# A change to a kernel

A Trainium2 kernel in raw Bass. Each change is traced through the code before it is run; then its result is given, and at the end why.

## The inputs

From the reference program:

~~~python
D_MODEL = 1024
BATCH = 1
SEQ = 1024
DEPTH = 1
CTX_LEN = 256
GRID_W = 64
GDN_HEADS = 4
GDN_DK = 128
GDN_DV = 128
GDN_CONV = 5
GDN_CHUNK = 64
DIFF_HEADS = 4
DIFF_DK = 64
DIFF_DV = 2 * DIFF_DK
Q_BLOCK = 128
ROPE_THETA = 10000.0
D_MIX = GDN_HEADS * GDN_DV + DIFF_HEADS * DIFF_DV
GDN_QK = GDN_HEADS * GDN_DK
GDN_QKV = 2 * GDN_QK + GDN_HEADS * GDN_DV
GDN_Z = GDN_HEADS * GDN_DV
GDN_GATES = 2 * GDN_HEADS
GDN_COLS = GDN_QKV + GDN_Z + 2 * GDN_GATES
DIFF_QK = DIFF_HEADS * 2 * DIFF_DK
DIFF_COLS = 2 * DIFF_QK + DIFF_HEADS * DIFF_DV
IN_COLS = GDN_COLS + DIFF_COLS
MOE_GROUPS = 4
EXPERTS_PER_GROUP = 8
N_EXPERTS = MOE_GROUPS * EXPERTS_PER_GROUP
TOPK_IN_GROUP = 2
D_EXPERT = 512
EXPERT_BLOCK = 128
LN_EPS = 1e-5
NORM_EPS = 1e-6
kernel_name = 'hybrid_gdn_diffattn_hmoe_block'
~~~

The reference program's inputs, by name, type and shape:

~~~text
x: float32 [1, 1024, 1024]
c: float32 [1, 1024]
ctx: float32 [1, 256, 1024]
c_ctx: float32 [1024]
w_ada: float32 [1, 1024, 6144]
b_ada: float32 [1, 6144]
w_in: float32 [1, 1024, 3600]
conv_w: float32 [1, 5, 1536]
gdn_a_log: float32 [1, 2, 4]
gdn_dt_bias: float32 [1, 2, 4]
gdn_norm_w: float32 [1, 128]
diff_lambda: float32 [1, 4, 64]
diff_norm_w: float32 [1, 128]
w_out: float32 [1, 1024, 1024]
ln1_g: float32 [1, 1024]
ln1_b: float32 [1, 1024]
w_router_group: float32 [1, 1024, 4]
b_router_group: float32 [1, 4]
w_router_expert: float32 [1, 1024, 32]
b_router_expert: float32 [1, 32]
w_expert_gate: float32 [1, 32, 1024, 512]
w_expert_up: float32 [1, 32, 1024, 512]
w_expert_down: float32 [1, 32, 512, 1024]
ln2_g: float32 [1, 1024]
ln2_b: float32 [1, 1024]
~~~

## The kernel

This version passes the check below. Parts that the changes do not touch are left out, as marked.

~~~python
import math
from contextlib import ExitStack, contextmanager
import numpy as np
import concourse.bass as bass
from concourse import mybir
F32 = mybir.dt.float32
I32 = mybir.dt.int32
F32R = mybir.dt.float32r
ALU = mybir.AluOpType
ACT = mybir.ActivationFunctionType
AX = mybir.AxisListType.X
P = 128
D = 1024
KD = D // P
SEQ, CTX = 1024, 256
TL, TC = SEQ // P, CTX // P
TT = TL + TC
TOK = SEQ + CTX
# ... lines 19 to 21 left out
NC = 512
CONV = 5
NMOD = 6 * D
NG, NE, EG = 4, 32, 8
DE = 512
# ... lines 27 to 33 left out
COUNT = 96
SMALL = COUNT + P
SLOTS = 3
RUN = 8
HOT = 229312 - 4 * 4 * KD * DE
COLD = HOT - 4 * 2 * KD * DE
# ... lines 40 to 44 left out
TAIL_AT = [DIFF_AT + HD, DIFF_AT, DIFF_AT + 2 * HD, 3 * HD]
# ... lines 46 to 51 left out
        self.eng, self.sem, self.base, self.n = eng, sem, 0, 0
# ... lines 53 to 67 left out
class Machine:
    def __init__(self, nc, dram):
        self.nc, self.dram = nc, dram
        self.top, self.limit = 16512, 229312
        self.high = 229312 - 4 * (H * TOK + TT * HD + TT * 16)
        self.psum = nc.alloc_psum_tensor("psum", [P, 8 * NC], F32)
        self.keep = {}
    def sb(self, name, shape, dt=F32):
        size = 4 * int(np.prod(shape[1:]))
        t = self.nc.alloc_sbuf_tensor_at(name, shape, dt, offset=self.top)
        self.top += -(-size // 32) * 32
        assert self.top <= self.limit, f"{name} ends at {self.top}"
        return t
    def bank(self, b, n=NC, at=0):
        return self.psum[:, b * NC + at:b * NC + at + n]
    def sem(self, name, lasting=False):
        s = self.nc.alloc_semaphore(name)
        if not lasting:
            self.phase_sems.append(s)
        return s
    def scratch(self, name, shape, dt=F32):
        self.dram[name] = self.nc.dram_tensor(name, shape, dt, kind="Internal").ap()
# ... lines 90 to 94 left out
def one(ap, i):
    return ap[bass.ds(i, 1)]
# ... lines 97 to 100 left out
def layer_norm_stats(nc, dve, link, st, mv, src, plain=False):
    for c in range(2):
        last = nc.vector.bn_stats(st[:, c, :], src[:, c * NC:(c + 1) * NC])
    link(last, plain=plain)
# ... lines 105 to 107 left out
PIECE = GW // 4
class Modulation:
    def __init__(self, m, g, bank, ring, part):
        self.m, self.g, self.bank, self.ring, self.part = m, g, bank, ring, part
        self.loaded = [m.sem(f"ada_loaded{g}_{u}") for u in range(len(ring))]
# ... lines 113 to 138 left out
                                          m.keep["ident"][at:at + 32, at:at + 2], start=True, stop=True, tile_position=(at, 0))
# ... lines 140 to 151 left out
def normed_input(m):
# ... lines 153 to 156 left out
    small = m.sb("small", [P, SMALL])
    m.spare["choice"] = m.top
    csil = m.keep["csil"] = m.sb("csil", [P, KD, 32])
    m.keep.update(mask=mask, modT=modT, ident=mask[:, 0, :], ones=mask[:, 1, :], tri=[mask[:, 2, :], mask[:, 3, :]],
                  before=mask[:, 4, :], neg=[mask[:, 5, :], mask[:, 6, :]])
    m.keep.update(small=small, eps_ln=small[:, 68:69], eps_norm=small[:, 69:70])
    ident = m.keep["ident"]
# ... lines 164 to 166 left out
    at = m.top
    hT = m.sb("hT", [P, KD, TOK])
    hT_rest = m.keep["hT_rest"] = nc.alloc_sbuf_tensor_at("hT_rest", [P, KD, TOK], F32R, offset=at)
    at = m.top
# ... lines 171 to 176 left out
    part = m.sb("ada_part", [P, PIECE])
# ... lines 178 to 187 left out
    loaded = [m.sem(f"x_loaded{u}") for u in range(TT)]
    stats, std, shifted, normed, turned = (m.sem("x_" + n) for n in ("stats", "std", "shifted", "normed", "turned"))
    low_kept, high_kept, headed, by_act, rested = (m.sem("x_" + n) for n in ("low_kept", "high_kept", "headed", "by_act", "rested"))
    own = m.sem("x_dve_link")
# ... lines 192 to 200 left out
    with nc.Block() as block:
# ... lines 202 to 286 left out
        def _(dve):
# ... lines 288 to 324 left out
            for k in range(KD):
                if k in BY_ACT:
                    dve.wait_ge(by_act, BY_ACT.index(k) + 1)
                    src = made[k]
                else:
                    modulate(k)
                    src = h[k % 2]
                dve.wait_ge(headed, k + 1)
                nc.vector.tensor_tensor(hT_rest[:, k, :], src[:, :], hT_head[:, k, :], ALU.subtract).then_inc(rested, 1)
    m.top = m.after_hT
# ... lines 335 to 347 left out
def load_tail(m, sp, g):
    at, loaded = TAIL_AT[g], m.keep["wt_loaded"][g % 2]
# ... lines 350 to 356 left out
def delta_inputs(m):
    nc, d, ident, hT_head, hT_rest = (m.nc, m.dram, m.keep["ident"], m.keep["hT_head"], m.keep["hT_rest"])
    gap = CONV // 2
    wide = TOK + gap
    at = m.top
# ... lines 362 to 366 left out
    top = m.top
# ... lines 368 to 373 left out
    first, first_rest = m.keep["wt"][0], m.keep["wt_rest"][0]
# ... lines 375 to 379 left out
    raw = [m.sb(f"raw{u}", [P, TT, P]) for u in range(2)]
# ... lines 381 to 391 left out
    own = m.sem("c_dve_link")
    PARTS = 3 * H
    QK = 2 * H
# ... lines 395 to 400 left out
    with nc.Block() as block:
# ... lines 402 to 410 left out
        def _(pool):
# ... lines 412 to 415 left out
            for c in range(PARTS):
                u, h = c % 2, c % H
                if c >= H:
                    pool.wait_ge(normed if c < QK else kept, c + 1)
                    src = nrm[u] if c < QK else raw[u]
                    dst = d["k" if c < QK else "v"][:, :, h * P:(h + 1) * P].rearrange("t p n -> p t n")
# ... lines 422 to 478 left out
        def _(act):
            for c in range(PARTS + 1):
# ... lines 481 to 486 left out
                if c < PARTS:
# ... lines 488 to 491 left out
                    if c >= H or c < 2:
                        src = m.psum[:, SEQ:TOK] if c >= H else hT_head[:, 0, SEQ:TOK]
# ... lines 494 to 576 left out
    m.top = top
def token_inputs(m):
    nc, d, ident = m.nc, m.dram, m.keep["ident"]
    hT, wt, wt_rest = (m.keep["hT_head"], m.keep["hT_rest"]), m.keep["wt"], m.keep["wt_rest"]
    top, m.limit = m.top, m.high
# ... lines 582 to 594 left out
    G, tri, ones, N = m.keep["G"], m.keep["tri"], m.keep["ones"], TT * H
# ... lines 596 to 615 left out
    at = m.high + 4 * H * TOK
# ... lines 617 to 625 left out
    own = m.sem("d_dve_link")
    stores = [(Q, t) for t in range(TL)] + [(Z, t) for t in range(TL)]
    def gate(k, r):
# ... lines 629 to 640 left out
    with nc.Block() as block:
# ... lines 642 to 757 left out
        def _(act):
# ... lines 759 to 809 left out
            def keep_turned(n, g, t):
                act.wait_ge(turned, n + 1)
                src = m.bank(5 + n % 2)
                if g == K:
                    dst, src = dkT[:, :, t * P:(t + 1) * P], src.rearrange("p (h n) -> p h n", h=H)
                else:
                    free_stage()
                    dst = stage[:, :]
                nc.scalar.activation(dst, src, ACT.Copy).then_inc(turned_kept, 1)
# ... lines 819 to 823 left out
        def _(dve):
# ... lines 825 to 836 left out
            def item(n, g, t):
# ... lines 838 to 842 left out
                if t >= TL:
                    link(nc.vector.tensor_copy(rc[:, :], m.bank(n % 3)))
                    dve.sem_inc(read, 1)
                    dve.sem_inc(roped, 1)
# ... lines 847 to 867 left out
            def step_gates():
# ... lines 869 to 893 left out
                tt(G[:, :, :, G_DECAY, :], lnb[:, :, :, :], gc[:, 0], ALU.subtract).then_inc(decayed, 1)
# ... lines 895 to 898 left out
    m.top = top
class Events:
    def __init__(self, m, label, names_of, lasting=False):
        self.names_of = names_of
        self.sems = [m.sem(f"{label}_{way}", lasting=lasting) for way in ("forward", "reverse")]
# ... lines 904 to 913 left out
class DeltaAhead:
    def __init__(self, m):
        nc, base = m.nc, m.keep["wt_at"]
        self.m = m
        at = [base[0] + 4 * (H * P) * n for n in range(6)]
        self.kT = [[nc.alloc_sbuf_tensor_at(f"e_kT{r}{u}", [P, H, P], F32, offset=at[3 * r + u]) for u in range(3)] for r in range(2)]
        self.compact = nc.alloc_sbuf_tensor_at("compact", [P, 3 + 2 * LEVELS32, P // 4], F32, offset=base[0] + 4 * (H * P) * 6)
        at = [base[2] + 4 * (H * P) * n for n in range(6)]
        self.rowb = [[nc.alloc_sbuf_tensor_at(f"e_rows{r}{u}", [P, H, P], F32, offset=at[2 * r + u]) for u in range(2)] for r in range(2)]
        self.dec = [nc.alloc_sbuf_tensor_at(f"e_dec{r}", [P, H, P], F32, offset=at[4 + r]) for r in range(2)]
        self.compact_loaded = m.sem("compact_loaded", lasting=True)
        self.kq_loaded = [[m.sem(f"e_kq_loaded{r}{u}", lasting=True) for u in range(3)] for r in range(2)]
        self.row_loaded = [[m.sem(f"e_row_loaded{r}{u}", lasting=True) for u in range(2)] for r in range(2)]
# ... lines 927 to 947 left out
def delta_rule(m):
    nc, d = m.nc, m.dram
    G, ahead = m.keep["G"], m.keep["ahead"]
    m.top = m.base
    top = m.top
# ... lines 953 to 958 left out
    def both(name, shape=W):
# ... lines 960 to 964 left out
    kt, vt, at, TTf, attn = (ring(n, 2) for n in ("k", "v", "at", "TT", "attn"))
    R, vn, vn2, S, Sx = (both(n) for n in ("R", "vn", "vn2", "S", "Sx"))
    osb = [nc.alloc_sbuf_tensor_at(f"e_o{r}", W, F32, offset=m.high - 4 * H * P * (4 - r)) for r in R2]
    next_q = m.keep["next_q"] = [nc.alloc_sbuf_tensor_at(f"f_qT{u}", W, F32, offset=m.high - 4 * H * P * (2 - u)) for u in R2]
    next_loaded = m.keep["next_q_loaded"] = [m.sem(f"f_q_loaded{u}", lasting=True) for u in R2]
    assert m.top <= m.keep["wt_at"][0]
    m.top = m.keep["wt_at"][3]
# ... lines 972 to 977 left out
    zeroed, own = m.sem("e_zeroed"), m.sem("e_dve_link")
    k_loaded, v_loaded = ([[m.sem(f"e_{n}_loaded{r}{u}") for u in R2] for r in R2] for n in ("k", "v"))
    stored = m.keep["o_stored"] = [m.sem(f"o_stored{r}", lasting=True) for r in R2]
# ... lines 981 to 1027 left out
    with nc.Block() as block:
        @block.sync
        def _(sp):
# ... lines 1031 to 1034 left out
            def load_kq(r, s):
# ... lines 1036 to 1039 left out
                for src, dst in ((d["kT"], kT), (d["qT"], qT))[:1 + with_out(s)]:
                    sp.dma_start(dst[r][s % 3][:, :, :], src[:, :, here].rearrange("h p n -> p h n")).then_inc(kq_loaded[r][s % 3], 16)
            def load_v(r, s):
                ago(dve_scan, sp, "R", r, s, 2)
                src = d["v"][tile(r, s)].rearrange("p (h n) -> p h n", h=H)
                sp.dma_start(vt[r][s % 2][:, :, :], src).then_inc(v_loaded[r][s % 2], 16)
            def load_k(r, s):
                ago(pe_scan, sp, "KV", r, s, 2)
                src = d["k"][tile(r, s)].rearrange("p (h n) -> p h n", h=H)
                sp.dma_start(kt[r][s % 2][:, :, :], src).then_inc(k_loaded[r][s % 2], 16)
# ... lines 1050 to 1307 left out
        def _(dve):
            tt, cp, stt = nc.vector.tensor_tensor, nc.vector.tensor_copy, nc.vector.scalar_tensor_tensor
# ... lines 1310 to 1394 left out
    m.top = top
class Choice:
    def __init__(self, m):
        self.m = m
        self.eg, self.oh = m.sb("r_eg", [P, TL, NG]), m.sb("r_group", [P, TL, NG])
        self.pick, self.li = m.sb("r_pick", [P, TL, NG, EG]), m.sb("r_li", [P, TL, EG])
        self.ohs = [m.sb(f"r_first{j}", [P, TL, EG]) for j in range(2)]
        self.E, self.M = m.sb("r_E", [P, 2, TL, NE]), m.sb("r_M", [P, TL, NE], F32R)
# ... lines 1403 to 1408 stand in the diff
        here = slice(a, z)
        link = Link(dve, self.own)
        link.base = self.linked
        def wide(ap, w):
            return ap.unsqueeze(2).to_broadcast([P, n, w])
        def first_of(out, values, top_, w):
            tie = self.v["tie"][:, here]
            link(tt(out, values, wide(top_, w), ALU.is_equal))
            link(tt(out, out, self.desc[w].unsqueeze(1).to_broadcast([P, n, w]), ALU.mult))
            link(red(tie, out, AX, ALU.max))
            link(tt(out, out, wide(tie, w), ALU.is_equal))
        lg, li, oh = self.m.keep["lg"][:, here, :], self.li[:, here, :], self.oh[:, here, :]
        gmax, m1, m2 = (self.v[k][:, here] for k in ("gmax", "m1", "m2"))
        link(tt(lg, lg, self.m.keep["rb"][:, :].unsqueeze(1).to_broadcast([P, n, NG + NE]), ALU.add))
        g, e = self.m.keep["lg"][:, here, 0:NG], self.m.keep["lg"][:, here, NG:]
        link(red(gmax, g, AX, ALU.max))
        link(tt(self.eg[:, here, :], g, wide(gmax, NG), ALU.subtract))
        first_of(oh, g, gmax, NG)
        by_group = oh.unsqueeze(3).to_broadcast([P, n, NG, EG])
        link(tt(self.pick[:, here, :, :], e.rearrange("p t (g e) -> p t g e", g=NG), by_group, ALU.mult))
        link(red(li, self.pick[:, here, :, :].rearrange("p t g e -> p t e g"), AX, ALU.add))
        link(red(m1, li, AX, ALU.max))
        first_of(self.ohs[0][:, here, :], li, m1, EG)
        link(nc.vector.scalar_tensor_tensor(li, self.ohs[0][:, here, :], -BIG, li, ALU.mult, ALU.add))
        link(red(m2, li, AX, ALU.max))
        first_of(self.ohs[1][:, here, :], li, m2, EG)
        for j in range(2):
            last = tt(self.E[:, j, here, :].rearrange("p t (g e) -> p t g e", g=NG), by_group,
                      self.ohs[j][:, here, :].unsqueeze(2).to_broadcast([P, n, NG, EG]), ALU.mult)
# ... lines 1438 to 1443 stand in the diff
        self.of, self.orv, self.z = ([m.sb(f"g_{n}{u}", [P, HD]) for u in range(2)] for n in ("of", "or", "z"))
        self.Y = [m.sb(f"g_Y{u}", [P, 2 * H, P]) for u in range(2)]
        self.sq = m.nc.alloc_sbuf_tensor_at("g_sq", [P, 2 * H, P], F32, offset=m.high - 4 * 4 * H * P)
# ... lines 1447 to 1450 left out
        self.loaded = [m.sem(f"g_loaded{u}", lasting=True) for u in range(2)]
        self.own = m.sem("g_mix_link", lasting=True)
        self.joined, self.rooted, self.normed, self.turned, self.kept, self.rested, self.summed = (
            m.sem("g_" + n, lasting=True) for n in ("joined", "rooted", "normed", "turned", "kept", "rested", "summed"))
        self.linked = 0
    def load(self, sp, t):
# ... lines 1457 to 1459 left out
        for dst, src in ((self.of[u][:, :], d["o"][0, t + TC]), (self.orv[u][:, :], d["o"][1, TT - 1 - t]), (self.z[u][:, :], d["z"][t]),
                         (self.Y[u][:, H:, :].rearrange("p h n -> p (h n)"), d["od"][t])):
            sp.dma_start(dst, src).then_inc(self.loaded[u], 16)
    def first_heads(self, t):
        return self.Y[t % 2][:, 0:H, :].rearrange("p h n -> p (h n)")
    def join(self, dve, t):
        u = t % 2
        dve.wait_ge(self.loaded[u], 64 * (t // 2) + 64)
# ... lines 1468 to 1480 left out
        u, tt = t % 2, self.m.nc.vector.tensor_tensor
        link = Link(dve, self.own)
        link.base = self.linked
# ... lines 1484 to 1496 left out
            last = m.nc.tensor.transpose(m.psum[:, k * P:(k + 1) * P], self.Y[t % 2][:, k, :], m.keep["ident"])
# ... lines 1498 to 1511 left out
def attention(m):
    nc, d, ident = m.nc, m.dram, m.keep["ident"]
    dkT, dv = m.keep["dkT"], m.keep["dv"]
    m.top = m.base
# ... lines 1516 to 1519 left out
    m.after = m.top
# ... lines 1521 to 1527 left out
    top = m.top
# ... lines 1529 to 1554 left out
    own = m.sem("f_dve_link")
    HEAD_AT, REST_AT = range(3, 3 + 3 * KD, 3), range(4, 4 + 3 * KD, 3)
    JOINS, SQUARES = (20, 21), 21
# ... lines 1558 to 1561 left out
    with nc.Block() as block:
        @block.sync
        def _(sp):
# ... lines 1565 to 1574 left out
            for dst, src in ((nw[:, :], d["norm_cols"]),
                             (rep_mod[:, :], d["mod_rows"][2:3, :].to_broadcast([P, D])),
                             (w_out[:, :, :], d["w_out"].rearrange("(k p) n -> p k n", p=P))):
                sp.dma_start(dst, src).then_inc(w_loaded, 16)
# ... lines 1579 to 1594 left out
        def _(pe):
            def score(n, piece):
# ... lines 1597 to 1604 left out
                key = piece * NC
# ... lines 1606 to 1651 left out
        def _(act):
            def exp(n, c, a, z, part, done):
                act.wait_ge(maxed[c], n + 1)
                nc.scalar.activation(E[n % 2][c][:, a:z], scores(c, a, z), ACT.Exp, bias=mx[n % 2][c][:, 2:3],
                                     scale=SC, accum_out=rs[n % 2][c][:, part:part + 1]).then_inc(done, 1)
# ... lines 1657 to 1661 left out
            for n in range(-1, HEADS + 2):
# ... lines 1663 to 1676 left out
                if n in HEAD_AT:
                    k = HEAD_AT.index(n)
                    act.wait_ge(w_scaled, k + 1)
                    nc.scalar.activation(w_head[:, k, :], w_out[:, k, :], ACT.Copy).then_inc(w_headed, 1)
                if 0 <= n - SQUARES < 8:
                    t, part = divmod(n - SQUARES, 4)
# ... lines 1683 to 1689 left out
        def _(dve):
            link = Link(dve, own)
            def sum_lambda():
# ... lines 1693 to 1697 left out
                nc.vector.tensor_reduce(lsum[:, :], lprod[:, :, :], AX, ALU.add).then_inc(dve_lam, 1)
# ... lines 1699 to 1729 left out
            for n in range(-1, HEADS + 2):
# ... lines 1731 to 1743 left out
                if n in REST_AT:
                    k = REST_AT.index(n)
                    dve.wait_ge(w_headed, k + 1)
                    nc.vector.tensor_tensor(w_rest[:, k, :], w_out[:, k, :], w_head[:, k, :], ALU.subtract).then_inc(w_rested, 1)
# ... lines 1748 to 1753 left out
    m.top = top
def mixed_output(m):
    nc, d, ident, modT = m.nc, m.dram, m.keep["ident"], m.keep["modT"]
    raw = m.keep["raw"] = {"hidden": nc.alloc_sbuf_tensor_at("raw_hidden", [P, SLOTS, 2, KD, DE], F32, offset=COLD)}
# ... lines 1758 to 1764 stand in the diff
    m.scratch("xn2", [SEQ, D])
    R2 = range(2)
    def twice(name, shape):
        return [m.sb(f"g_{name}{u}", shape) for u in R2]
# ... lines 1769 to 1771 left out
    xt, x1, xn = (twice(n, [P, D]) for n in ("xt", "x1", "xn"))
    st = m.sb("g_st", [P, 2, 6])
    mv, sd = ([twice(f"{n}{w}", [P, k]) for w in R2] for n, k in (("mv", 2), ("sd", 1)))
    x_loaded, x1_stored, xn_stored = ([m.sem(f"g_{n}{u}") for u in R2] for n in ("x_loaded", "x1_stored", "xn_stored"))
# ... lines 1776 to 1781 stand in the diff
    small_loaded, order, x_half_kept = m.sem("g_small_loaded"), m.sem("g_dve_link"), m.sem("g_x_half_kept")
    x = d["tokens"].rearrange("(t p) n -> t p n", p=P)
    xn2 = d["xn2"].rearrange("(t p) n -> t p n", p=P)
    with nc.Block() as block:
        @block.sync
        def _(sp):
# ... lines 1788 to 1799 left out
            sp.dma_start(w_route[:, :, :], d["w_route"].rearrange("(k p) n -> p k n", p=P)).then_inc(route_loaded, 16)
            sp.dma_start(m.keep["ids"][:, :], d["ids"]).then_inc(small_loaded, 16)
            sp.dma_start(m.keep["rb"][:, :], d["rep_route"]).then_inc(small_loaded, 16)
            for t in range(TL):
                if t + 2 < TL:
                    outputs.load(sp, t + 2)
                if t + 1 < TL:
                    load_x(t + 1)
# ... lines 1808 to 1813 stand in the diff
                sp.wait_ge(x1_stored[u], 16 * (TL // 2))
                sp.wait_ge(xn_stored[u], 16 * (TL // 2))
            sp.wait_ge(small_loaded, 32)
        @block.scalar
        def _(act):
# ... lines 1819 to 1838 left out
            def keep_logits(t):
                act.wait_ge(routed, t + 1)
                nc.scalar.activation(lg[:, t, :], m.bank(6, NG + NE), ACT.Copy).then_inc(lg_kept, 1)
            def gate(t):
# ... lines 1843 to 1862 left out
        def _(dve):
            link = Link(dve, order)
            tt, stt = nc.vector.tensor_tensor, nc.vector.scalar_tensor_tensor
            def add(t, c):
# ... lines 1867 to 1874 left out
                stt(x1[u][:, here], xt[u][:, here], ALPHA, m.bank(2 + c), ALU.mult, ALU.add).then_inc(taken, 1)
# ... lines 1876 to 1880 left out
            def norm(t):
# ... lines 1882 to 1886 left out
                stt(x1[u][:, :], x1[u][:, :], sd[0][u][:, :], rep_ln[:, 1, :], ALU.mult, ALU.add).then_inc(shaped, 1)
                dve.wait_ge(shaped, t + 1)
                layer_norm_stats(nc, dve, link, st, mv[1][u], x1[u])
                dve.sem_inc(stats[1], 1)
            def norm_again(t):
# ... lines 1892 to 1894 left out
                if t < TL - 1:
                    stt(nb[u][:, :], mv[1][u][:, 0:1], -1.0, sd[1][u][:, :], ALU.mult, ALU.mult).then_inc(shifted, 1)
                    return
                dve.wait_ge(x_turned, t - 1)
                dve.wait_ge(xn_stored[u], 16 * (t // 2))
# ... lines 1900 to 1905 stand in the diff
                if t == 0:
                    outputs.join(dve, 2)
                if t + 1 < TL:
                    outputs.keep_rest(dve, t + 1)
                if t + 2 < TL:
                    outputs.mix(dve, t + 2)
# ... lines 1912 to 1918 stand in the diff
                    dve.wait_ge(ln_loaded, 16)
                norm(t)
# ... lines 1921 to 1929 left out
        def _(pe):
            def project(t, c):
# ... lines 1932 to 1935 left out
                for k in range(KD):
                    for n, w in enumerate((w_head, w_rest)):
# ... lines 1938 to 1942 left out
            def turn_x(t):
                pe.wait_ge(x_normed, t + 1)
                if t:
                    pe.wait_ge(x_kept, t)
# ... lines 1947 to 1953 stand in the diff
                if t:
                    pe.wait_ge(lg_kept, t)
                else:
# ... lines 1957 to 1962 stand in the diff
                if t + 1 < TL:
# ... lines 1964 to 1978 stand in the diff
    h = slot_of(u)
    def load(n, dst, done):
        src = m.dram[f"w_{n}"].rearrange("e (k p) n -> e p k n", p=P)
        sp.dma_start(dst, one(src, e).rearrange("e p k n -> (e p) k n")).then_inc(done, 16)
    def load_runs(n, dst, done):
        src = m.dram[f"w_{n}"].rearrange("e (a p r) n -> e p a (r n)", p=P, r=RUN)
        sp.dma_start(dst.rearrange("p (a r) n -> p a (r n)", r=RUN), one(src, e).rearrange("e p a n -> (e p) a n")).then_inc(done, 16)
    def hidden():
        if copied and place is not SLOTS - 1:
            sp.wait_ge(copied["hidden"], (place - (SLOTS - 1)) * KD)
        load_runs("gate", raw["hidden"][:, h, 0, :, :], loaded["hidden"][h])
        load_runs("up", raw["hidden"][:, h, 1, :, :], loaded["hidden"][h])
    def down():
        if copied:
            sp.wait_ge(copied["down"], (place - 1) * KE)
        load("down", raw["down"][:, u % 2, :, :], loaded["down"][u % 2])
    return hidden, down
KE = DE // P
LONG = 8
def routing(m, block):
    nc, d, small = m.nc, m.dram, m.keep["small"]
    choice = m.keep["choice"]
    gate = m.keep["gate"] = m.sb("gate", [P, 2, TL])
    row = m.keep["row"] = m.sb("row", [P, 2, TL], I32)
    m.after_rows = m.top
    plan = m.keep["plan"] = m.sb("plan", [P, PLAN], I32)
# ... lines 2005 to 2011 stand in the diff
    gathered = m.keep["gathered"] = [m.sem(f"i_gathered{u}", lasting=True) for u in range(2)]
# ... lines 2013 to 2019 stand in the diff
    sums_of = m.sb("r_sums_of", [P, 2, P], F32R)
    v = {n: m.sb("r_" + n, [P, TL]) for n in "gsum e2 den".split()}
    total, x, nblk, some, key, pos, ends, base = (m.sb("r_" + n, [P, NE]) for n in "total x nblk some key pos ends base".split())
    own_col = m.sb("r_own_col", [P, NE])
    key_col, pos_col, nblk_col, used, last_, planf = (m.sb("r_" + n, [P, 1]) for n in "key_col pos_col nblk_col used last planf".split())
    threes, by_three, by_two = (m.sb("r_" + n, [P, 1]) for n in "threes by_three by_two".split())
    some_long, short = (m.sb("r_" + n, [P, NE]) for n in "some_long short".split())
    before_key, before_pos = m.sb("r_before_key", [P, NE], F32R), m.sb("r_before_pos", [P, NE], F32R)
    rank = m.sb("r_rank", [P, TL, NE])
# ... lines 2029 to 2039 left out
    ordered, order_turned, planned, listed, turned, picked, token_summed, token_ready = (
        m.sem("r_" + n) for n in "ordered order_turned planned listed turned picked token_summed token_ready".split())
    lowered, numbered, split = m.sem("r_lowered"), m.sem("r_numbered"), m.sem("r_split")
    PARTS = ((0, 4), (4, 10), (10, PICKS))
# ... lines 2044 to 2059 stand in the diff
        for u in range(2):
            pool.indirect_dma_start(out=xg[u][:, :], out_offset=None, in_=d["xn2"],
                                    in_offset=bass.IndirectOffsetOnAxis(ap=tok[:, u:u + 1], axis=0)).then_inc(gathered[u], 16)
    @block.vector
    def _(dve):
        link = Link(dve, dve_did)
        tt, ts, red = nc.vector.tensor_tensor, nc.vector.tensor_scalar, nc.vector.tensor_reduce
        stt, cp = nc.vector.scalar_tensor_tensor, nc.vector.tensor_copy
        number = small[:, COUNT:COUNT + NE]
        identity = m.keep["ident"][:, 0:NE]
        def nearest(dst, src, scale, shift):
            link(ts(x_of(dst), src, scale, shift, ALU.mult, ALU.add))
            link(ts(x_of(dst), x_of(dst), EXACT, None, ALU.add))
            link(ts(dst, x_of(dst), -EXACT, None, ALU.add))
        def x_of(dst):
            return x[:, 0:dst.shape[-1]]
        def column(dst, values):
            link(tt(own_col[:, :], values, identity, ALU.mult))
            link(red(dst, own_col[:, :], AX, ALU.add))
        choice.choose(dve, TL // 2, TL)
        dve.sem_inc(chosen, 1)
        dve.wait_ge(counted, 1)
# ... lines 2082 to 2087 stand in the diff
        link(ts(some[:, :], nblk[:, :], 1.0, None, ALU.min))
        link(red(used[:, :], some[:, :], AX, ALU.add))
        link(ts(some_long[:, :], nblk[:, :], LONG - 0.5, None, ALU.is_gt))
        link(red(threes[:, :], some_long[:, :], AX, ALU.add))
        link(ts(by_three[:, :], used[:, :], 1.5, -0.5, ALU.mult, ALU.add))
        link(stt(by_two[:, :], used[:, :], 2.0, threes[:, :], ALU.mult, ALU.subtract))
        link(ts(by_two[:, :], by_two[:, :], -1.0, None, ALU.add))
        column(nblk_col[:, :], nblk[:, :])
        link(ts(nblk_col[:, :], nblk_col[:, :], float(SUB), None, ALU.mult))
# ... lines 2097 to 2110 left out
        red(lists[:, 0:1], closed[:, :], AX, ALU.add).then_inc(ordered, 1)
        dve.wait_ge(order_turned, 1)
        cp(plan[0:1, PLAN_EXPERT:PLAN_EXPERT + NE], m.psum[0:1, 6 * NC:6 * NC + NE]).then_inc(planned, 1)
# ... lines 2114 to 2121 left out
        stt(in_part[:, :], part_of[:, :], -float(P), flat_row, ALU.mult, ALU.add).then_inc(split, 1)
# ... lines 2123 to 2127 left out
        for a, z in PARTS:
            tt(row_hot[:, a:z, :], in_part[:, a:z].unsqueeze(2).to_broadcast([P, z - a, P]),
               small[:, COUNT:COUNT + P].unsqueeze(1).to_broadcast([P, z - a, P]), ALU.is_equal).then_inc(picked, 1)
# ... lines 2131 to 2149 left out
        link(red(v["gsum"][:, :], eg[:, :, :], AX, ALU.add))
        link(ts(v["den"][:, :], v["e2"][:, :], 1.0, None, ALU.add))
        link(tt(v["den"][:, :], v["den"][:, :], v["gsum"][:, :], ALU.mult))
        link(nc.vector.reciprocal(gate[:, 0, :], v["den"][:, :]))
        link(tt(gate[:, 1, :], gate[:, 0, :], v["e2"][:, :], ALU.mult))
        dve.wait_ge(turned, 1)
        cp(ranks[0:1, :], m.psum[0:1, 5 * NC:5 * NC + RANKS]).then_inc(routed, 1)
    @block.scalar
    def _(act):
# ... lines 2159 to 2186 stand in the diff
                    pe.wait_ge(picked, done + 1)
            last = nc.tensor.matmul(m.bank(2, QUADS), row_hot[:, n, :], part_hot[:, n, :], start=(n == 0), stop=(n == PICKS - 1))
# ... lines 2189 to 2194 stand in the diff
        routing(m, block)
        experts(m, block)
def experts(m, block):
    nc, d, ident, modT, plan, ranks, tok = (m.nc, m.dram, *(m.keep[n] for n in ("ident", "modT", "plan", "ranks", "tok")))
    raw, loads = m.keep["raw"], m.keep["raw_loaded"]
    top = m.top
    m.scratch("yb", [QUADS * P, D])
    x1 = m.keep["x1"] = [nc.alloc_sbuf_tensor_at(f"j_x1{t}", [P, D], F32, offset=COLD + 4 * D * t) for t in range(TL)]
    rep_ln = m.keep["late_ln"] = nc.alloc_sbuf_tensor_at("j_rep_ln", [P, 2, D], F32, offset=COLD + 4 * D * TL)
    early = m.keep["early"] = m.sem("j_early", lasting=True)
    WIDE = D // SUBS
    U2 = range(2)
    now = m.keep["now"]
# ... lines 2208 to 2210 left out
    m.top, m.limit = m.spare["masks"]
# ... lines 2212 to 2214 left out
    nothing = m.sb("i_nothing", [P, D // KD])
    m.top, m.limit = m.spare["choice"]
# ... lines 2217 to 2223 stand in the diff
    stored = [m.sem(f"i_stored{u}") for u in U2]
    x_turned = [m.sem(f"i_x_turned{u}") for u in U2]
    x_kept = [m.sem(f"i_x_kept{u}") for u in U2]
    silued, mixed, h_turned, y_kept = (m.sem("i_" + n) for n in ("silued", "mixed", "h_turned", "y_kept"))
# ... lines 2228 to 2248 left out
    def place_of(eng, b):
        return eng.value_load(ranks[0:1, b:b + 1], min_val=0, max_val=NE - 1)
    def third(value):
        return (value * 43) >> 7
    def wait_down_loaded(eng, place):
        eng.wait_ge(loads["down"][0], ((place >> 1) + 1) * 16)
        eng.wait_ge(loads["down"][1], (((place + 1) >> 1) + 1) * 16)
# ... lines 2256 to 2262 stand in the diff
        return ap.rearrange("p (w b x) -> p w b x", w=2, x=SUB)
    def columns_of(ap, j):
# ... lines 2265 to 2270 left out
    def _(sp):
        sp.wait_ge(routed, 1)
        experts_ = sp.value_load(plan[0:1, PLAN_EXPERTS:PLAN_EXPERTS + 1], min_val=2, max_val=NE)
        nq = sp.value_load(plan[0:1, PLAN_QUADS:PLAN_QUADS + 1], min_val=LOW, max_val=QUADS)
        def follow(place, u):
# ... lines 2276 to 2281 stand in the diff
            for u in range(3, 3 + AHEAD):
                with sp.If(AHEAD * i + u < experts_):
                    follow(AHEAD * i + u, u)
        sp.wait_ge(copied["hidden"], experts_ * KD)
# ... lines 2286 to 2289 left out
        with sp.Fori(0, QUADS - LOW) as j:
            with sp.If(nq < j + LOW + 1):
                sp.dma_start(flat(one(ybq, j + LOW)).rearrange("p (k n) -> p k n", k=KD), nothing[:, :].unsqueeze(1).to_broadcast([P, KD, D // KD])).then_inc(nothing_stored, 16)
            with sp.If(j + LOW < nq):
                sp.sem_inc(nothing_stored, 16)
        sp.wait_ge(nothing_stored, 16 * (QUADS - LOW))
        sp.sem_inc(all_stored, 1)
# ... lines 2297 to 2306 left out
    def _(pe):
# ... lines 2308 to 2313 left out
        def hidden(b, u, s, place, ks):
            pe.wait_ge(copied["hidden"], place * KD + ks[-1] + 1)
            for k in ks:
# ... lines 2317 to 2320 left out
                last.then_inc(used["hidden"], 1)
        def down(b, s, place):
# ... lines 2323 to 2325 left out
            pe.wait_ge(copied["down"], place * KE + KE)
            for k in range(KE):
# ... lines 2328 to 2331 left out
                last.then_inc(used["down"], 1)
# ... lines 2333 to 2347 left out
        first = place_of(pe, 0)
# ... lines 2349 to 2357 left out
    def _(act):
# ... lines 2359 to 2368 left out
        def gate(b, s):
            act.wait_ge(used["hidden"], b * KD + KD)
            act.wait_ge(mixed, b)
            nc.scalar.activation(hs[:, :], hidden_bank(s)[:, 0:P], ACT.Silu).then_inc(silued, 1)
        def copy_down(place, b):
            wait_down_loaded(act, place)
            for k in range(KE):
                act.wait_ge(used["down"], b * KE + k + 1)
                nc.scalar.activation(now["down"][:, k, :], down_slot(place, k), ACT.Copy).then_inc(copied["down"], 1)
# ... lines 2378 to 2392 left out
                act.dma_start(ybt[q, j], yo[u][j * SUB:(j + 1) * SUB, :, :]).then_inc(stored[u], 16)
        act.wait_ge(routed, 1)
# ... lines 2395 to 2403 stand in the diff
        act.wait_ge(stored[0], ((nq + 1) >> 1) * (16 * SUBS))
        act.wait_ge(stored[1], (nq >> 1) * (16 * SUBS))
        act.sem_inc(all_stored, 1)
    @block.vector
    def _(dve):
        def copy_hidden(at, counts, b):
            for first in range(SLOTS):
                dve.wait_ge(loads["hidden"][slot_of(first)], counts[first])
            loaded = raw["hidden"][:, bass.ds(at, 1), :, :, :].rearrange("p a w k n -> p (a w) k n")
            for k in range(KD):
                dve.wait_ge(used["hidden"], b * KD + k + 1)
                nc.vector.tensor_copy(now["hidden"][:, :, k, :], loaded[:, :, k, :]).then_inc(copied["hidden"], 1)
        def look(b):
            place = place_of(dve, b)
            counts = [nc.vector.snap((third(place + SLOTS - first) + (1 if first else 0)) * 32) for first in range(SLOTS)]
            return place, nc.vector.snap(hidden_slot(place)), counts
        def keep_y(b, i, u, s):
            dve.wait_ge(used["down"], b * KE + KE)
# ... lines 2422 to 2424 left out
        def mix(b, s):
# ... lines 2426 to 2428 left out
            if b >= 2:
                dve.wait_ge(used["down"], (b - 1) * KE)
# ... lines 2431 to 2441 left out
        dve.wait_ge(routed, 1)
        dve.wait_ge(gate_loaded, 16 * (SUBS + 2))
# ... lines 2444 to 2452 stand in the diff
        ahead = [after, look(2)]
        mix(0, 0)
        blocks(dve, block=body)
    m.top = top
def combine(m):
    nc, d, gate, row, ident = m.nc, m.dram, m.keep["gate"], m.keep["row"], m.keep["ident"]
    x1, rep_ln, early = m.keep["x1"], m.keep["late_ln"], m.keep["early"]
    m.top, m.limit = m.after_rows, COLD
    y1, y2, acc = ([m.sb(f"j_{n}{t}", [P, D]) for t in range(TL)] for n in ("y1", "y2", "acc"))
    m.top, m.limit = COLD + 4 * D * (TL + 2), 229312
# ... lines 2463 to 2466 left out
    diagonal, summed, std, own = (m.sem("j_" + n) for n in ("diagonal", "summed", "std", "dve_link"))
# ... lines 2468 to 2475 left out
    with nc.Block() as block:
# ... lines 2477 to 2517 left out
        def _(dve):
            link = Link(dve, own)
            tt, stt = nc.vector.tensor_tensor, nc.vector.scalar_tensor_tensor
            nc.vector.tensor_scalar(by_alpha[:, :], ident, ALPHA, None, ALU.mult)
            tt(by_gate[:, :, :, :].rearrange("p j t n -> p (j t) n"), ident.unsqueeze(1).to_broadcast([P, 2 * TL, P]),
               gate[:, :, :].rearrange("p j t -> p (j t)").unsqueeze(2).to_broadcast([P, 2 * TL, P]), ALU.mult).then_inc(diagonal, 1)
# ... lines 2524 to 2530 left out
            def centre(t):
                dve.wait_ge(stats, t + 1)
                stt(acc[t][:, :], sums(t), mv[t][:, 0:1], rep_ln[:, 0, :], ALU.subtract, ALU.mult).then_inc(centred, 1)
            def shape(t):
                dve.wait_ge(std, t + 1)
                nc.vector.reciprocal(sd[t][:, :], sd[t][:, :]).then_inc(inverted, 1)
                if t not in BY_POOL:
                    dve.wait_ge(inverted, t + 1)
                    dve.wait_ge(centred, t + 1)
                    for here in pieces(t):
                        stt(acc[t][:, here], acc[t][:, here], sd[t][:, :], rep_ln[:, 1, here], ALU.mult, ALU.add).then_inc(dve_ready, 1)
# ... lines 2542 to 2568 left out
def constants():
# ... lines 2570 to 2579 left out
    small = np.zeros((P, SMALL), np.float32)
# ... lines 2581 to 2598 left out
def kernel(x, c, ctx, c_ctx, w_ada, b_ada, w_in, conv_w, gdn_a_log, gdn_dt_bias, gdn_norm_w,
# ... lines 2600 to 2624 left out
    dram = {}
    for name, a in arrays.items():
        a = arrays[name] = np.ascontiguousarray(a)
        dram[name] = nc.dram_tensor("in_" + name, a.shape, mybir.dt.from_np(a.dtype), kind="ExternalInput").ap()
    dram["out"] = nc.dram_tensor("out", (SEQ, D), F32, kind="ExternalOutput").ap()
# ... lines 2630 to 2632 left out
~~~

## The check

Each version is built for the chip and then run in the instruction-level simulator with its race detector on. The run must end, and the outputs must be finite and agree with the reference within bounds. A version can fail by a data race, a semaphore race, a deadlock, NaN or inf, wrong values, a read of memory that it has not written, or a refusal by the build. The simulator fills memory that was never written with NaN and refuses most reads of bytes that still belong to an earlier tile.

## Change 1, to the kernel above

~~~diff
--- before.py
+++ after.py
@@ -1403,6 +1403,7 @@
         self.v = {n: m.sb("r_" + n, [P, TL]) for n in "gmax tie m1 m2".split()}
         self.desc = {NG: m.keep["small"][:, 0:4], EG: m.keep["small"][:, 4:12]}
         self.own, self.linked = m.sem("r_choice", lasting=True), 0
+        self.first_hot, self.first = m.sb("r_first_hot", [P, NE]), m.sb("r_first", [P, 1], I32)
     def choose(self, dve, a, z):
         nc, n = self.m.nc, z - a
         tt, red = nc.vector.tensor_tensor, nc.vector.tensor_reduce
@@ -1438,6 +1439,9 @@
         link(last)
         link(tt(self.M[:, here, :], self.E[:, 0, here, :], self.E[:, 1, here, :], ALU.add))
         self.linked += link.n
+def spare_turns(m, count):
+    for _ in range(count):
+        m.nc.tensor.transpose(m.bank(7, P), m.keep["ident"], m.keep["ident"])
 class HeadOutputs:
     def __init__(self, m):
         self.m = m
@@ -1758,7 +1762,10 @@
     lg, w_head, w_rest = (m.keep[n] for n in ("lg", "w_out_head", "w_out_rest"))
     top, m.top, m.limit = m.top, m.high, 229312
     rep_ln = m.sb("rep_ln", [P, 2, D])
-    w_route = m.sb("w_route", [P, KD, NG + NE])
+    w_route = nc.alloc_sbuf_tensor_at("w_route", [P, KD, NG + NE], F32, offset=m.high - 4 * KD * P)
+    m.keep["raw_loaded"] = {n: [m.sem(f"w_{n}_loaded{u}", lasting=True) for u in range(k)] for n, k in (("hidden", SLOTS), ("down", 2))}
+    choice = m.keep["choice"]
+    early_chosen, early_counted, first_known = (m.sem("g_" + n) for n in ("early_chosen", "early_counted", "first_known"))
     m.top, m.limit = top, m.keep["outputs_at"]
     ln_loaded, route_loaded = m.sem("g_ln_loaded"), m.sem("g_route_loaded")
     m.scratch("x1", [TL, P, D])
@@ -1776,6 +1783,8 @@
     projected, taken = m.sem("g_projected"), m.sem("g_taken")
     stats, std = ([m.sem(f"g_{n}{w}") for w in R2] for n in ("stats", "std"))
     nb = twice("nb", [P, 1])
+    early_total, early_key, early_own = (m.sb("g_early_" + n, [P, NE]) for n in ("total", "key", "own"))
+    early_top, early_at = (m.sb("g_early_" + n, [P, 1]) for n in ("top", "at"))
     shifted = m.sem("g_shifted")
     shaped, x_normed, x_turned, x_kept, routed, lg_kept = (
         m.sem("g_" + n) for n in ("shaped", "x_normed", "x_turned", "x_kept", "routed", "lg_kept"))
@@ -1808,6 +1817,8 @@
                 if t:
                     store_x1(t - 1)
                     store_xn(t - 1)
+            sp.wait_ge(first_known, 1)
+            load_first(m, sp, "hidden")
             store_x1(TL - 1)
             store_xn(TL - 1)
             for u in R2:
@@ -1900,6 +1911,16 @@
                 link(nc.vector.tensor_scalar(xn[u][:, :], x1[u][:, :], mv[1][u][:, 0:1], sd[1][u][:, :], ALU.subtract, ALU.mult))
                 dve.wait_ge(x_normed, TL - 1)
                 dve.sem_inc(x_normed, 1)
+            def pick_first():
+                number = m.keep["small"][:, COUNT:COUNT + NE]
+                dve.wait_ge(early_counted, 1)
+                link(nc.vector.tensor_reduce(early_total[:, :], m.bank(7, TL // 2 * NE, 2 * P).rearrange("p (t e) -> p e t", e=NE), AX, ALU.add))
+                link(stt(early_key[:, :], early_total[:, :], float(NE), number, ALU.mult, ALU.subtract))
+                link(nc.vector.tensor_reduce(early_top[:, :], early_key[:, :], AX, ALU.max))
+                link(nc.vector.tensor_scalar(choice.first_hot[:, :], early_key[:, :], early_top[:, :], None, ALU.is_equal))
+                link(tt(early_own[:, :], choice.first_hot[:, :], number, ALU.mult))
+                link(nc.vector.tensor_reduce(early_at[:, :], early_own[:, :], AX, ALU.add))
+                nc.vector.tensor_copy(choice.first[:, :], early_at[:, :]).then_inc(first_known, 1)
             outputs.mix(dve, 1)
             for t in range(TL):
                 add(t, 0)
@@ -1912,7 +1933,10 @@
                 if t == TL - 2:
                     dve.wait_ge(small_loaded, 32)
                     dve.wait_ge(lg_kept, TL // 2)
-                    m.keep["choice"].choose(dve, 0, TL // 2)
+                    choice.choose(dve, 0, TL // 2)
+                    dve.sem_inc(early_chosen, 1)
+                if t == TL - 1:
+                    pick_first()
                 add(t, 1)
                 statistics(t)
                 if t == 0:
@@ -1947,7 +1971,7 @@
                 for k in range(KD):
                     last = nc.tensor.transpose(m.psum[:, 4 * NC + k * P:4 * NC + (k + 1) * P], xn[t % 2][:, k * P:(k + 1) * P], ident)
                 last.then_inc(x_turned, 1)
-            def route(t):
+            def route(t, turns_between=0):
                 pe.wait_ge(x_kept, t + 1)
                 if t == TL - 1:
                     pe.wait_ge(x_half_kept, 1)
@@ -1957,6 +1981,8 @@
                     pe.wait_ge(route_loaded, 16)
                 for k in range(KD):
                     last = nc.tensor.matmul(m.bank(6, NG + NE), h2T[t % 2][:, k, :], w_route[:, k, :], start=(k == 0), stop=(k == KD - 1))
+                    if k < KD - 1:
+                        spare_turns(m, turns_between)
                 last.then_inc(routed, 1)
             for t in range(TL):
                 project(t, 0)
@@ -1964,15 +1990,33 @@
                     outputs.turn(pe, t + 1)
                 if t >= 2:
                     route(t - 2)
+                if t == TL - 1:
+                    pe.wait_ge(early_chosen, 1)
+                    nc.tensor.matmul(m.bank(7, TL // 2 * NE, 2 * P), m.keep["ones"], choice.M[:, 0:TL // 2, :].rearrange("p t e -> p (t e)").bitcast(F32),
+                                     start=True, stop=True).then_inc(early_counted, 1)
                 project(t, 1)
                 if t:
                     turn_x(t - 1)
-            route(TL - 2)
+            spare_turns(m, 29)
+            route(TL - 2, 1)
+            spare_turns(m, 6)
             turn_x(TL - 1)
+            spare_turns(m, 11)
             route(TL - 1)
     m.top, m.limit = m.after, HOT
 def slot_of(place):
-    return (place + 1) % SLOTS
+    return (place + 2) % SLOTS
+def load_first(m, sp, part):
+    raw, loaded = m.keep["raw"], m.keep["raw_loaded"]
+    e = sp.value_load(m.keep["choice"].first[0:1, 0:1], min_val=0, max_val=NE - 1)
+    if part == "hidden":
+        for w, n in enumerate(("gate", "up")):
+            src = m.dram[f"w_{n}"].rearrange("e (a p r) n -> e p a (r n)", p=P, r=RUN)
+            dst = raw["hidden"][:, slot_of(0), w, :, :].rearrange("p (a r) n -> p a (r n)", r=RUN)
+            sp.dma_start(dst, one(src, e).rearrange("e p a n -> (e p) a n")).then_inc(loaded["hidden"][slot_of(0)], 16)
+    else:
+        src = m.dram["w_down"].rearrange("e (k p) n -> e p k n", p=P)
+        sp.dma_start(raw["down"][:, 0, :, :], one(src, e).rearrange("e p k n -> (e p) k n")).then_inc(loaded["down"][0], 16)
 def expert_loader(m, sp, place, u, copied=None):
     plan, raw, loaded = m.keep["plan"], m.keep["raw"], m.keep["raw_loaded"]
     e = sp.value_load(plan[0:1, bass.ds(place + PLAN_EXPERT, 1)], min_val=0, max_val=NE - 1)
@@ -2005,7 +2049,8 @@
     ranks = m.keep["ranks"] = m.sb("ranks", [P, RANKS], I32)
     tok = m.keep["tok"] = m.sb("tok", [P, QUADS + 2], I32)
     raw = m.keep["raw"]
-    m.keep["raw_loaded"] = {n: [m.sem(f"w_{n}_loaded{u}", lasting=True) for u in range(k)] for n, k in (("hidden", SLOTS), ("down", 2))}
+    loads = m.keep["raw_loaded"]
+    copied = m.keep["copied"] = {n: m.sem(f"i_{n}_copied") for n in ("hidden", "down")}
     rep_g = m.keep["rep_g"] = m.sb("rep_g", [P, D // SUBS])
     run_mod = m.keep["run_mod"] = m.sb("run_mod", [P, 2, KD])
     xg = m.keep["xg"] = [m.sb(f"i_x{u}", [P, D]) for u in range(2)]
@@ -2013,7 +2058,7 @@
     gate_loaded = m.keep["gate_loaded"] = m.sem("r_gate_loaded")
     routed = m.keep["routed"] = m.sem("r_routed")
     raw["down"] = m.sb("raw_down", [P, 2, DE // P, D])
-    m.keep["now"] = {"hidden": m.sb("now_hidden", [P, 2, KD, DE]), "down": m.sb("now_down", [P, DE // P, D])}
+    now = m.keep["now"] = {"hidden": m.sb("now_hidden", [P, 2, KD, DE]), "down": m.sb("now_down", [P, DE // P, D])}
     top = m.top
     ids, eg = m.keep["ids"], choice.eg
     N = NE
@@ -2044,16 +2089,13 @@
     EXACT = 12582912.0
     @block.sync
     def _(sp):
+        load_first(m, sp, "down")
         for j in range(SUBS):
             here = d["mod_rows"][5:6, j * (D // SUBS):(j + 1) * (D // SUBS)]
             sp.dma_start(rep_g[j * SUB:(j + 1) * SUB, :], here.to_broadcast([SUB, D // SUBS])).then_inc(gate_loaded, 16)
         for w in range(2):
             sp.dma_start(run_mod[:, w, :].rearrange("p (a r) -> p a r", r=RUN),
                          d["mod_rows"][3 + w].rearrange("(a p r) -> p a r", p=P, r=RUN)).then_inc(gate_loaded, 16)
-        sp.wait_ge(planned, 1)
-        for place in range(2):
-            for part in expert_loader(m, sp, place, place):
-                part()
     @block.gpsimd
     def _(pool):
         pool.wait_ge(token_ready, 1)
@@ -2082,6 +2124,7 @@
         link(red(total[:, :], m.bank(1, TL * NE).rearrange("p (t e) -> p e t", e=NE), AX, ALU.add))
         nearest(nblk[:, :], total[:, :], 1.0 / SUB, 0.5 - 0.5 / SUB)
         link(stt(key[:, :], nblk[:, :], 2.0 * NE, number, ALU.mult, ALU.subtract))
+        link(stt(key[:, :], choice.first_hot[:, :], 1.0e5, key[:, :], ALU.mult, ALU.add))
         column(key_col[:, :], key[:, :])
         ts(before_key[:, :], key[:, :], key_col[:, :], None, ALU.is_lt).then_inc(keyed, 1)
         tt(v["e2"][:, :], choice.v["m2"][:, :], choice.v["m1"][:, :], ALU.subtract).then_inc(lowered, 1)
@@ -2159,28 +2202,38 @@
         for n, part in enumerate(("ones", "before")):
             last = nc.scalar.activation(sums_of[:, n, :], m.keep[part], ACT.Copy)
         last.then_inc(rounded, 1)
+        act.wait_ge(loads["hidden"][slot_of(0)], 32)
+        for k in range(KD):
+            nc.scalar.activation(now["hidden"][:, :, k, :], raw["hidden"][:, slot_of(0), :, k, :], ACT.Copy).then_inc(copied["hidden"], 1)
         act.wait_ge(chosen, 1)
         nc.scalar.activation(eg[:, :, :], eg[:, :, :], ACT.Exp).then_inc(act_did, 1)
         act.wait_ge(lowered, 1)
         nc.scalar.activation(v["e2"][:, :], v["e2"][:, :], ACT.Exp).then_inc(act_did, 1)
+        act.wait_ge(loads["down"][0], 16)
+        for k in range(KE):
+            nc.scalar.activation(now["down"][:, k, :], raw["down"][:, 0, k, :], ACT.Copy).then_inc(copied["down"], 1)
     @block.tensor
     def _(pe):
         ones, before = sums_of[:, 0, :], sums_of[:, 1, :]
         every = choice.M[:, :, :].rearrange("p t e -> p (t e)")
+        spare_turns(m, 42)
         pe.wait_ge(rounded, 1)
         pe.wait_ge(chosen, 1)
         nc.tensor.matmul(m.bank(1, TL * NE), ones, every, start=True, stop=True).then_inc(counted, 1)
         nc.tensor.matmul(m.bank(0, TL * NE), before, every, start=True, stop=False)
+        spare_turns(m, 13)
         pe.wait_ge(keyed, 1)
         nc.tensor.matmul(m.bank(3, NE), ones[0:NE, :], before_key[0:NE, :], start=True, stop=True).then_inc(sorted_, 1)
         for t in range(1, TL):
             nc.tensor.matmul(m.bank(0, (TL - t) * NE, t * NE), ones, every[:, 0:(TL - t) * NE], start=False, stop=False)
+        spare_turns(m, 30)
         pe.wait_ge(placed_, 1)
         nc.tensor.matmul(m.bank(4, NE), ones[0:NE, :], before_pos[0:NE, :], start=True, stop=True).then_inc(based, 1)
         nc.tensor.matmul(m.bank(0, TL * NE), ones[0:NE, :], before_pos[0:NE, :].unsqueeze(1).to_broadcast([NE, TL, NE]),
                          start=False, stop=True).then_inc(numbered, 1)
         pe.wait_ge(ordered, 1)
         nc.tensor.matmul(m.psum[0:1, 6 * NC:6 * NC + P], lists[:, 0:1], m.keep["ident"], start=True, stop=True).then_inc(order_turned, 1)
+        spare_turns(m, 32)
         for n in range(PICKS):
             for done, (first, _) in enumerate(PARTS):
                 if n == first:
@@ -2189,6 +2242,7 @@
         last.then_inc(token_summed, 1)
         pe.wait_ge(listed, 1)
         nc.tensor.matmul(m.psum[0:1, 5 * NC:5 * NC + P], lists[:, 1:2], m.keep["ident"], start=True, stop=True).then_inc(turned, 1)
+        spare_turns(m, 22)
     m.top = top
 def routed_experts(m):
     with m.nc.Block() as block:
@@ -2217,7 +2271,7 @@
     xm = [m.sb(f"i_xm{u}", [P, KD, P]) for u in U2]
     rep_g, run_mod, mod_ready = m.keep["rep_g"], m.keep["run_mod"], m.sem("i_mod_ready")
     routed, gate_loaded, first_kept = m.keep["routed"], m.keep["gate_loaded"], m.sem("i_first_kept")
-    copied = {n: m.sem(f"i_{n}_copied") for n in now}
+    copied = m.keep["copied"]
     used = {n: m.sem(f"i_{n}_used") for n in now}
     all_stored = m.sem("i_all_stored")
     nothing_ready, nothing_stored = m.sem("i_nothing_ready"), m.sem("i_nothing_stored")
@@ -2256,7 +2310,7 @@
     def down_slot(place, k):
         return raw["down"][:, bass.ds(place & 1, 1), k, :].rearrange("p a n -> p (a n)")
     def hidden_slot(place):
-        return nc.s_assert_within(place + 1 - third(place + 1) * SLOTS, 0, SLOTS - 1)
+        return nc.s_assert_within(place + 2 - third(place + 2) * SLOTS, 0, SLOTS - 1)
     def run_columns(x, k):
         return x[:, :].rearrange("t (a p r) -> t a r p", p=P, r=RUN)[:, k // RUN, k % RUN, :]
     def by_blocks(ap):
@@ -2276,6 +2330,7 @@
             for part in expert_loader(m, sp, place, u, copied if u > 1 else None):
                 part()
         AHEAD = 2 * SLOTS
+        follow(1, 1)
         with sp.If(2 < experts_):
             follow(2, 2)
         with sp.Fori(0, (NE - 3 + AHEAD - 1) // AHEAD) as i:
@@ -2395,9 +2450,6 @@
         act.sem_inc(loads["down"][1], 16)
         act.wait_ge(mod_ready, 1)
         shape(0, 0, (0, KD))
-        act.wait_ge(loads["down"][0], 16)
-        for k in range(KE):
-            nc.scalar.activation(now["down"][:, k, :], raw["down"][:, 0, k, :], ACT.Copy).then_inc(copied["down"], 1)
         gate(0, 0)
         ahead = [place_of(act, 0), place_of(act, 1)]
         nq = (blocks(act, block=body, end=store) + (SUBS - 1)) >> 2
@@ -2444,9 +2496,6 @@
         nc.vector.tensor_scalar(run_mod[:, 1, :], run_mod[:, 1, :], 1.0, None, ALU.add).then_inc(mod_ready, 1)
         for first in range(1, SLOTS):
             dve.sem_inc(loads["hidden"][slot_of(first)], 32)
-        dve.wait_ge(loads["hidden"][slot_of(0)], 32)
-        for k in range(KD):
-            nc.vector.tensor_copy(now["hidden"][:, :, k, :], raw["hidden"][:, slot_of(0), :, k, :]).then_inc(copied["hidden"], 1)
         here, (after, at, counts) = place_of(dve, 0), look(1)
         with dve.If(here < after):
             copy_hidden(at, counts, 0)
~~~

### Trace

1. Diff in order.
   - `Choice`: adds `first_hot` and `first` (I32).
   - `spare_turns`: transposes into bank 7, columns 0-127.
   - `w_route` moves to `m.high - 4*KD*P`; `raw_loaded` is created earlier; three new semaphores.
   - Five small `early_*` tiles.
   - SP waits `first_known`, then `load_first(hidden)`.
   - DVE gets `pick_first`; `early_chosen` is raised at t=6.
   - PE: `route` takes spare turns; a new matmul writes bank 7, columns 256-383.
   - `slot_of` becomes `(place + 2) % SLOTS`.
   - Routing: `copied` is created there, SP loads `down`, and the `planned` wait and first loads go.
   - `key` gains 1e5 for the picked expert. ACT copies place 0's hidden and down; PE gets spare turns.
   - Experts: `hidden_slot` shifts, `follow(1, 1)` is added, and both old place-0 copies are removed.

2. Addresses. `HOT` = 229312 - 65536 = 163776; `COLD` = 131008. A hidden slot is 2*8*512*4 = 32768 bytes. Slot 0 is 131008-163776, slot 1 ends at 196544, and slot 2 at 229312. `m.high` = 229312 - 4*(5120+5120+160) = 187712. `rep_ln` is 8192 bytes, to 195904. Its old neighbour `w_route` (1152 bytes) would reach 197056 and cross slot 2. It now sits at 183616-184768. The early load goes to `slot_of(0)` = 2, from 196544, clear of `rep_ln`.

3. Does the new `w_route` meet a live tile? `g_sq` starts at 187712-8192 = 179520, holds 8*128*4 = 4096 bytes and ends at exactly 183616. `f_qT0` and `f_qT1` fill 183616-187712 and belong to attention, whose block has ended. The placement of `w_out_head`, `lg` and `outputs_at` is left out; nothing printed overlaps.

4. Old data in slot 2: `dkT` and `dv` lie from 187712 upward and are attention inputs. The DMA is issued in the following block, so their readers are behind the block end. Routing allocates only up to `HOT`.

5. `pick_first`. M rows 0-3 are written by `choose(dve, 0, TL // 2)`, whose `link` calls precede `sem_inc(early_chosen, 1)`. PE waits for it and multiplies by `ones`: N = 4*32 = 128, so columns 256+128 = 384 fit one bank. `M` is F32R, bitcast to F32, matching F32 `ones`. DVE waits `early_counted` and reads `p e t`. The key is 32*total - number, distinct per expert, so `is_equal` gives one hot. Each intermediate passes through `link`. The last copy to I32 raises `first_known`, which SP awaits before `value_load`. All these tiles are written before being read.

6. Does the new chain close a cycle? In iteration 7 DVE does `add(7, 0)`, then waits for PE. PE does `project(7, 0)`, `route(5)`, and the count matmul. `route(5)` needs `turn_x(5)`, issued in iteration 6, and lg_kept 5. `project(7, 1)`, whose result DVE needs next, comes after the count matmul. SP stands at `first_known` only after its loop and still owes `store_x1(7)` and `store_xn(7)`, which no printed consumer before `pick_first` needs. No cycle appears.

7. Bank 7: `outputs.turn` uses banks 0-1, `project` 2-3, `turn_x` 4-5 and `route` 6. Bank 7 holds the count. Can `spare_turns(m, 29)` collide with the DVE reduction of the count? The Trainium skill's PSUM page warns that different addresses in one bank and quadrant still collide. Before the 29 turns, PE passes `project(7, 1)` and `turn_x(6)`; the latter waits `x_normed >= 7`. Tile 6 needs the `shifted` raised in `norm_again(6)`. If that call sits in DVE iteration 7 after `norm`, it follows `pick_first` and orders the read. The call sites are in left-out lines 1921-1929. If it sits in iteration 6, only the length of `project(7, 1)` and `turn_x(6)` separates the accesses. This stays open and is the chief risk.

8. The other spare turns share the bank safely: `route(TL-2, 1)` interleaves writes to bank 7 with a group in bank 6, whose written-bits are separate. In routing the open group is in bank 0 and picks in bank 2. Spare turns write bank 7, which no printed routing reader touches.

9. First hidden load. Two DMAs raise `loads["hidden"][2]` by 32. The semaphore is lasting, so crossing the block end does not lose it. ACT waits 32 and copies eight pieces into `now`, raising `copied["hidden"]` to 8. PE for place 0, piece 7 waits 8. DVE copies place 1 only after `used["hidden"] >= 1`, ordered behind ACT through PE. The removed DVE wait for 32 was tied to the removed copy; for later places `counts` covers it.

10. Slot arithmetic. Places 0,1,2,3 take 2,0,1,2; `hidden_slot` is (place+2) mod 3, the same. Pre-increments use `slot_of(1)` = 0 and `slot_of(2)` = 1. For place 1, counts are third(4)=1 → 32; third(3)+1=2 → 64; third(2)+1=1 → 32. They equal one load; a pre-increment plus a load; a pre-increment. Place 3 reuses slot 2 after `copied >= 8`, place 4 reuses slot 0 after 16. Correct.

11. `raw["down"][0]`: SP raises 16, ACT waits 16 and copies four pieces. Place 2's reload waits `copied["down"] >= 4`. Place 1 goes to half 1. ACT's early down copy is before `routed`, but its wait on `loads["down"][0]` depends only on SP's first instructions, so that wait cannot hang. `copied` is now shared under one key, with each increment present once.

12. The removed `planned` wait: `follow(1, 1)` stands after `sp.wait_ge(routed, 1)`. DVE raises `routed` after `planned` and its queue is strict FIFO, so the plan is written. Slot 0 lies below `HOT`, where routing scratch may be. The load comes after `routed`, behind `turned` on PE and so behind the picks. Formerly place 2 used this slot under the same wait.

13. ACT writes `now` during routing. `now` is allocated before `top = m.top`, and printed scratch is bumped above it. The picks' allocation is in lines left out.

14. Is place 0 the picked expert? 64*nblk stays far below 1e5, so its key is greatest, and a token in the first half makes its nblk at least 1. The final mapping through `by_three` and `by_two` is left out. It takes a sorted rank, and rank 0 to place 0 is the natural end, though unseen. The added `stt` is linked before `column` reads `key`.

15. Experts may reuse the choice area. SP's second read of `choice.first` precedes its gate DMAs, so DVE's `gate_loaded` wait and ACT's down wait both follow it. Added sizes are small, and their totals cannot be formed.

16. Weighing: addresses, counts and waits agree. The riskiest new access is the DVE reduction of bank 7 beside the 29 turns; `pe.wait_ge(x_normed, t + 1)` in `turn_x(6)` is the line that would close it, given the unseen placement of `norm_again(6)`. The rank mapping comes next. No printed line fails, so a pass is expected.

Verdict before the run: it passes the check (chance of passing: 72 in 100).

### Result

The version failed with a data race.

~~~text
PsumBankConflict: PSUM bank conflict (core 0): PE WRITE(psum) and the earlier DVE READ(psum) both use PSUM bank 7, partitions 0-31, and nothing orders them: the earlier instruction is DVE instruction #1284 and engine PE is only synchronized with DVE instructions through #1281.
Prior Instruction I-14233 : DVE TensorReduce wait:S[g_early_counted]>=1 out=[dt.float32@g_early_total_13521_set:[[32, 128], [1, 32]]] in=[dt.float32@psum_set+3840:[[4096, 128], [1, 32], [32, 4]]] op=AluOpType.add axis=AxisListType.X  update:S[g_dve_link]++1
Current Instruction I-14920 :  PE Matmult out=[dt.float32@psum_set+3584:[[4096, 128], [1, 128]]] in=[dt.float32@mask_49_set:[[896, 128], [1, 128]], dt.float32@mask_49_set:[[896, 128], [1, 128]]] start_tensor_calc=True stop_tensor_calc=True is_transpose=True tile_size=(128, 128) tile_position=(0, 0) 
~~~

## Trying a fix

Step 7 left this open. PE's I-14920 is a transpose at psum+3584 (bank 7), most likely the first of `spare_turns(m, 29)`; DVE read #1284 is the `early_total` reduction, and PE is ordered only through #1281. PE needs a wait on `first_known` there.

~~~diff
--- before.py
+++ after.py
@@ -1998,4 +1998,5 @@
                 if t:
                     turn_x(t - 1)
+            pe.wait_ge(first_known, 1)
             spare_turns(m, 29)
             route(TL - 2, 1)
~~~

`first_known` rises from the last copy of `pick_first`, behind the linked reduction, so every later turn follows the read. No cycle appears: `pick_first` needs only `early_counted`, which PE raises before `project(7, 1)`. SP's wait on the same count is undisturbed, and no tile is added. The remaining risk is a hidden second fault, such as the early hidden load meeting an unseen tile, or the unseen rank mapping. Chance of passing: 84 in 100.

The patched version passed the check.

The pass confirms that the missing order was between PE's turns and the reduction; the patched version was not run on a chip. The patch cures the fault. It gives up overlap of the turns with the rest of `pick_first`; a signal raised when the reduction completes would be order enough. "`pick_first` needs only `early_counted`" is too narrow: DVE first runs `add(t, 0)` for t = 7, whose PE work `project(t, 0)` is issued earlier. Part of `add` is left out, so that no cycle appears there rests on the run having ended.

## Why change 1 failed

Accesses by two engines to one PSUM bank and quadrant need an order even at disjoint columns: the Trainium skill's PSUM page says that an overlap in time raises `PSUM_COLLISION` and gives wrong reads. A chip is exposed if the accesses overlap; whether they would in time is not run. `early_counted` orders only the write before the read. Before the change no printed line of this block used bank 7.

The trace in hindsight. Step 7 found the exact pair and asked the right question, then left it open. Its escape was that `norm_again(6)` might follow `pick_first`, so that `x_normed >= 7` in `turn_x(6)` would order the read. The message refutes any such path.

Step 16 then turned this open risk into an expected pass with "No printed line fails". What is printed pointed the other way: the only printed wait on `first_known` was `sp.wait_ge(first_known, 1)`, and no printed PE wait between the count matmul and `spare_turns(m, 29)` names a semaphore raised by `pick_first`. The length of `project(7, 1)` and `turn_x(6)`, which step 7 weighed as the only separation in one case, orders nothing.

Step 8 opened with "The other spare turns share the bank safely" and spoke of interleaving in `route(TL-2, 1)`. For those turns and the 6 after them it gave no order against the DVE read, and none is printed. The last 11 did have one: they stand behind `turn_x(TL - 1)`, whose wait for `x_normed` needs DVE's `dve.sem_inc(x_normed, 1)` for the last tile, and that tile's `add(t, 1)` and `norm(t)` come after `pick_first`. The wait in the patched version covers them all.

To carry over. When an instruction, filler transposes included, touches a PSUM bank and quadrant that another engine also reads or writes, find the wait, direct or through other engines, that puts one access after the other has completed; either may come first. Disjoint columns or a long matmul run between them is no order.
